# A change to a kernel

A Trainium2 kernel in raw Bass. Each change is traced through the code before it is run; then its result is given, and at the end why.

## The inputs

From the reference program:

~~~python
D_MODEL = 1024
BATCH = 1
SEQ = 512
DEPTH = 2
DEC_BATCH = 8
DEC_SEQ = 16
PAST_LEN = 256
CHUNK = 64
HEAD_DIM = 64
N_MLSTM_HEADS = 4
N_ATT_HEADS = 8
N_POOL_GROUPS = 4
POOL_GROUP_DIM = 64
POOL_WINDOWS = (2, 4, 8, 16)
POOL_HIST = 15
D_MLSTM = N_MLSTM_HEADS * HEAD_DIM
D_ATT = N_ATT_HEADS * HEAD_DIM
D_POOL = N_POOL_GROUPS * POOL_GROUP_DIM
D_MIX = D_MLSTM + D_ATT + D_POOL
N_IDX_HEADS = 4
D_IDX = 64
TOPK_MAX = 256
IDX_QBLK = 32
N_BUCKETS = 32
MAX_DISTANCE = 128
D_FF = 2816
N_EXPERTS = 8
TOP_K = 2
D_FF_EXPERT = 1408
N_DENSE = (DEPTH + 1) // 2
N_MOE = DEPTH // 2
D_IN = 4 * D_MLSTM + 2 * N_MLSTM_HEADS + 3 * D_ATT + N_IDX_HEADS * D_IDX + D_IDX + N_IDX_HEADS + D_POOL
FORGET_BIAS = 3.0
EPS = 1e-6
kernel_name = 'hybrid_streaming_mlstm_dsa_pool_step'
_drawn_inputs = setup_inputs
def setup_inputs(seed: int = 0) -> dict:
    key = jax.random.key(seed)
    keys = list(jax.random.split(key, 40))
    counter = [0]
    def nrm(shape, scale=1.0):
        k = keys[counter[0]]
        counter[0] += 1
        return jax.random.normal(k, shape, jnp.float32) * scale
    D = D_MODEL
    inputs = {
        'x_prompt': nrm((BATCH, SEQ, D)),
        'x_sample': nrm((DEC_BATCH, DEC_SEQ, D)),
        'c_prompt': nrm((BATCH, D)),
        'c_sample': nrm((DEC_BATCH, D)),
        'cache_k': nrm((DEPTH, DEC_BATCH, PAST_LEN, N_ATT_HEADS, HEAD_DIM)),
        'cache_v': nrm((DEPTH, DEC_BATCH, PAST_LEN, N_ATT_HEADS, HEAD_DIM)),
        'cache_kidx': nrm((DEPTH, DEC_BATCH, PAST_LEN, D_IDX)),
        'state_C': nrm((DEPTH, DEC_BATCH, N_MLSTM_HEADS, HEAD_DIM, HEAD_DIM), 0.5),
        'state_n': nrm((DEPTH, DEC_BATCH, N_MLSTM_HEADS, HEAD_DIM)),
        'state_m': nrm((DEPTH, DEC_BATCH, N_MLSTM_HEADS)),
        'state_pool': nrm((DEPTH, DEC_BATCH, POOL_HIST, D_POOL)),
        'rel_bias': nrm((N_BUCKETS, N_ATT_HEADS), 0.5),
        'norm_g': 1.0 + nrm((DEPTH, 2, D), 0.02),
        'w_ada': nrm((DEPTH, D, 6 * D), 0.5 * D ** -0.5),
        'b_ada': nrm((DEPTH, 6 * D), 0.02),
        'w_in': nrm((DEPTH, D, D_IN), D ** -0.5),
        'b_gates': jnp.concatenate([nrm((DEPTH, N_MLSTM_HEADS), 0.1),
                                    FORGET_BIAS + nrm((DEPTH, N_MLSTM_HEADS), 0.1)], axis=-1),
        'w_pool': nrm((DEPTH, N_POOL_GROUPS, POOL_GROUP_DIM, POOL_GROUP_DIM), POOL_GROUP_DIM ** -0.5),
        'pool_scale': 1.0 + nrm((DEPTH, D_POOL), 0.02),
        'w_out': nrm((DEPTH, D_MIX, D), D_MIX ** -0.5),
        'w1': nrm((N_DENSE, D, D_FF), D ** -0.5),
        'w3': nrm((N_DENSE, D, D_FF), D ** -0.5),
        'w2': nrm((N_DENSE, D_FF, D), D_FF ** -0.5),
        'w_router': nrm((N_MOE, D, N_EXPERTS), D ** -0.5),
        'b_router': nrm((N_MOE, N_EXPERTS), 0.01),
        'we1': nrm((N_MOE, N_EXPERTS, D, D_FF_EXPERT), D ** -0.5),
        'we3': nrm((N_MOE, N_EXPERTS, D, D_FF_EXPERT), D ** -0.5),
        'we2': nrm((N_MOE, N_EXPERTS, D_FF_EXPERT, D), D_FF_EXPERT ** -0.5),
        'final_g': 1.0 + nrm((D,), 0.02),
    }
    return inputs
def setup_inputs(seed=0):
    import zlib
    import numpy as np
    out = dict(_drawn_inputs(seed))
    spreads = {}
    factors = {'pool_scale': 4.941, 'b_router': 5.067, 'final_g': 2.933}
    for name, (base, spread) in spreads.items():
        noise = np.random.default_rng([zlib.crc32(name.encode()), seed]).standard_normal(out[name].shape)
        drawn = base * np.exp(spread * noise) if base else spread * noise
        out[name] = __import__('jax').numpy.asarray(drawn.astype(out[name].dtype))
    for name, factor in factors.items():
        out[name] = (out[name] * factor).astype(out[name].dtype)
    return out
~~~

## The kernel

This version passes the check below. Parts that the changes do not touch are left out, as marked.

~~~python
import math
from contextlib import ExitStack
import numpy as np
import concourse.bass as bass
from concourse import mybir
P = 128
D = 1024
KD = D // P
TP = 512
NB, TS = 8, 16
T = TP + NB * TS
NT = T // P
NTP = TP // P
DEPTH = 2
# ... lines 15 to 23 left out
FE = 1408
NF = FE // P
NE = 8
RIDERS = 32
PASS = P + RIDERS
LEAST_RIDDEN = LEAST_PLAIN = 3
LEAST_PASSES = NE
MOST_RIDDEN = (2 * T - NE) // PASS + NE
MOST_PASSES = MOST_RIDDEN + LEAST_RIDDEN
MAX_PASSES = MOST_PASSES + 1
HALF = T // 2
# ... lines 35 to 37 left out
MARK = -3e38
# ... lines 39 to 44 left out
NSLOT = 4
SLOT = 2816
REGION = 16384
SCRATCH = 4684
# ... lines 49 to 52 left out
ADA_FIRST = 8
# ... lines 54 to 78 left out
TRIPS_AT, RIDDEN_TRIPS_AT = 31, 30
# ... lines 80 to 88 left out
RESIDUALS_BEFORE = {"out0": 0, "dense": 8, "out1": 24}
# ... lines 90 to 107 left out
    half, exact = NBUK // 2, NBUK // 4
# ... lines 109 to 127 left out
    def add(self, name, n=1):
# ... lines 129 to 132 left out
        if self.i is None or name not in self.step:
            return c
        return self.i * self.step[name] + (c - self.first * self.step[name])
    def enter(self, i, steps, first=0):
        self.i, self.step, self.first = i, steps, first
# ... lines 138 to 163 left out
def build(nc, a, c, o, d):
# ... lines 165 to 171 left out
    AX = mybir.AxisListType.X
    ctx = ExitStack()
    with ctx:
        def sb(name, shape):
            return ctx.enter_context(nc.sbuf_tensor(name, shape, F32))
        def sem(name):
            return ctx.enter_context(nc.semaphore(name))
        def along(ap, axis, n):
            u = ap.unsqueeze(axis)
            s = list(u.shape)
            s[axis] = n
            return u.broadcast_to(s)
        XT = sb("residual_t", [P, KD, T])
        MOD = sb("modulation_t", [P, DEPTH, 6 * KD, 1 + NB])
        VEC = sb("vectors_t", [P, 2 * P])
        ident = sb("ident", [P, P])
# ... lines 188 to 201 left out
        TABLE = ctx.enter_context(nc.sbuf_tensor("token_table", [P, 2, MAX_PASSES], I32))
        PASSES = ctx.enter_context(nc.sbuf_tensor("passes", [1, 32], I32))
        IDX = ctx.enter_context(nc.sbuf_tensor("pass_tokens", [P, 2], I32))
        NOTE = ctx.enter_context(nc.sbuf_tensor("wait_carriers", [P, 2], F32))
        CT9 = sb("conditions_t", [P, KD, 32])
        SUM4 = sb("group_sums", [P, 1 + NB])
        hidden_memory = nc.sbuf_tensor("hidden_t", [P, KD, T], F32)
        HT = hidden_memory.__enter__()
        scratch_memory = nc.sbuf_tensor("scratch", [P, SCRATCH], F32)
        TMP = scratch_memory.__enter__()
        mix_memory = nc.sbuf_tensor("mix_t", [P, KD, T], F32)
        MIX = mix_memory.__enter__()
# ... lines 214 to 216 left out
        REG = region_memory.__enter__()
# ... lines 218 to 221 left out
        def carver(t):
            at = [0]
            def carve(*shape, parts=P):
                n = int(np.prod(shape))
                v = t[0:parts, at[0]:at[0] + n]
                at[0] += n
                assert at[0] <= t.shape[1], at[0]
                names = "abcd"[:len(shape)]
                if len(shape) > 1:
                    v = v.rearrange(f"p ({' '.join(names)}) -> p {' '.join(names)}",
                                    **{k: s for k, s in zip(names[1:], shape[1:])})
                return v
            return carve
        HTf = HT[:, :, :].rearrange("p k t -> p (k t)")
# ... lines 236 to 251 left out
        _, DENSE_PRODUCT, _, SG = r(NF, HALF), r(NF, HALF), r(2, SLOT), r(2, HALF)
        r = carver(REG)
        _, _, _, PRODUCT, SGM = r(FE), r(6, FE), r(2 * NF, P), r(FE), r(FE)
        SGM_RIDERS, PRODUCT_RIDERS = r(RIDER_COLS), r(RIDER_COLS)
        h = carver(HTf)
        GR, YB = h(D), h(D)
        HRB = carver(MIX[:, :, :].rearrange("p k t -> p (k t)"))(NT, D)
# ... lines 259 to 264 stand in the diff
        GATE_DIAGONALS = r(2, NT, P)
        r = carver(REG)
        XIN, CIN, ROWS = r(NT, D), r(D, parts=1 + NB), r(2, P)
# ... lines 268 to 280 left out
        MQM, CPR, CTP = g(2, NB, P), g(MH, HD, parts=HD + 1), g(2, HD + 1)
# ... lines 282 to 292 left out
        QM, _, RL = MQM, g(2 * NB * P + 512), g(2, TP)
# ... lines 294 to 315 left out
        NTS, _ = g(P), g(2 * TP)
# ... lines 317 to 319 left out
        XGS, DENSE_XGS = (x.rearrange("p (k t) -> p k t", k=KD) for x in (REG[:, 3400:3400 + KD * P], TMP[:, 3072:3072 + KD * P]))
        g = carver(REG[:, 13312:])
        SS, SQ, DENSE_NTS, DIAG, NT2 = g(T), g(T), g(P), g(NT, P), g(2, TP)
        ROOTS = DIAG.rearrange("p t j -> p (t j)")
        ROOT, SQUARES, TOKEN_ROOT = (VEC[:, 160 + NT * i:160 + NT * (i + 1)] for i in range(3))
# ... lines 325 to 339 stand in the diff
        scratch_memory.__exit__(None, None, None)
        hidden_memory.__exit__(None, None, None)
        lower_memory = nc.sbuf_tensor("hidden_lower_parts", [P, KD, T], F32R)
        ZL = lower_memory.__enter__()
# ... lines 344 to 347 left out
        _, HI_IN_SCRATCH = z(SCRATCH - 3 * FE), z(3, FE)
        upper_memory = nc.sbuf_tensor("upper_parts", [P, KD, T], F32R)
        ZH = upper_memory.__enter__()
# ... lines 351 to 359 left out
        _, HI_IN_REGION, ACTH, ACTL = r(FE), r(6, FE), r(NF, P), r(NF, P)
# ... lines 361 to 363 left out
        MIXH, OUT_WHI = r(KD, T), r(2, KD * 256)
        MIXL = ZH
# ... lines 366 to 377 left out
        ctx.enter_context(nc.sbuf_tensor("before_expert_lower", [P, before_ring], F32))
        ERL = ctx.enter_context(nc.sbuf_tensor("expert_lower", [P, NPLACE, FE], F32R))
        ctx.enter_context(nc.sbuf_tensor("after_expert_lower", [P, NSLOT * SLOT + REGION - NPLACE * FE], F32))
        PS = ctx.enter_context(nc.psum_tensor("banks", [P, 8, 512], F32))
        for_act, for_dve = sem("banks_for_act"), sem("banks_for_dve")
        act_drained, dve_drained = sem("act_drained"), sem("dve_drained")
        stage_done = sem("stage_done")
        act_link, dve_link = sem("act_link"), sem("dve_link")
# ... lines 386 to 391 left out
        squares_ready, squares_added, residual_ready = sem("squares_ready"), sem("squares_added"), sem("residual_ready")
        root_ready, diag_ready = sem("root_ready"), sem("diag_ready")
        scaled_ready, modulated = sem("scaled_ready"), sem("modulated")
        sample_modulated = sem("sample_modulated")
# ... lines 396 to 416 left out
        k_rows_out = [sem("k_rows_out0"), sem("k_rows_out1")]
# ... lines 418 to 424 stand in the diff
        gathered_in, tokens_copied, tokens_known = sem("gathered_in"), sem("tokens_copied"), sem("tokens_known")
# ... lines 426 to 428 left out
        rows_turned, rows_rounded, rows_split = sem("rows_turned"), sem("rows_rounded"), sem("rows_split")
        product_turned, moe_product_rounded, product_split = sem("product_turned"), sem("moe_product_rounded"), sem("product_split")
        down_summed, moe_y_ready = sem("down_summed"), sem("moe_y_ready")
        riders_in, riders_turned, riders_ready = sem("riders_in"), sem("riders_turned"), sem("riders_ready")
# ... lines 433 to 440 left out
        moe_y_out, spare_filled = sem("moe_y_out"), sem("spare_filled")
# ... lines 442 to 448 left out
        before = [1] * ADA_FIRST
# ... lines 450 to 465 left out
        tiles = lambda t: slice(t * P, (t + 1) * P)
        halves = lambda half: slice(half * HALF, (half + 1) * HALF)
        SAMPLE = slice(TP, T)
        sel_at = lambda t: P * t * (t + 1) // 2
        def mod(l, i, k):
            return MOD[:, l, i * KD + k, :]
# ... lines 472 to 591 left out
        def _(pool):
            def load(s, *pairs):
                for dst, src in pairs:
                    pool.dma_start(dst, src).then_inc(s, 16)
# ... lines 596 to 619 left out
            for l in range(DEPTH):
# ... lines 621 to 674 left out
                after(f"sample_att{l}")
                load(pool_in,
# ... lines 677 to 682 stand in the diff
                           else o["new_k_sample"][l, :, :, :, :].rearrange("b t h d -> (b t) (h d)"))
                    load(k_rows_out[t % 2], (dst, KOUT[:, t, :]))
# ... lines 685 to 688 left out
                     (o["new_pool_prompt"][l, 0, :, :], PUO[P - HIST:P, 0, :]))
                for b in range(NB):
# ... lines 691 to 716 stand in the diff
                    def gather_riders():
                        pool.indirect_dma_start(GR_RIDERS[0:RIDERS, :], None, d["h_rows"],
                                                bass.IndirectOffsetOnAxis(ap=IDX[0:RIDERS, 1:2], axis=0),
                                                bounds_check=T - 1).then_inc(riders_in, 16)
                    def store_y(at, ready):
                        pool.wait_ge(moe_y_ready, ready)
                        pool.dma_start(y_of[at, 0:P, :].rearrange("i p n -> p (i n)"), YB[:, :]).then_inc(moe_y_out, 16)
                    def store_riders(at, ready):
                        pool.wait_ge(rider_y_ready, ready)
# ... lines 726 to 746 stand in the diff
                    with pool.Fori(0, ridden) as i:
                        steady(i, True)
                        store_riders(bass.ds(i, 1), i + 1)
                    for more in range(2):
                        steady(ridden + more, False)
                        store_riders(bass.ds(ridden + more, 1), ridden + (more + 1))
                    with pool.Fori(ridden + 2, trips) as i:
# ... lines 754 to 760 stand in the diff
                    after(f"ffn{l}")
                    for t in range(NT):
                        for dst, slot in ((YA, SLOT1), (YC, SLOT2)):
                            pool.indirect_dma_start(
                                dst[:, t, :], None, d["y_rows"],
                                bass.IndirectOffsetOnAxis(ap=slot[:, t:t + 1], axis=0),
                                bounds_check=MAX_PASSES * PASS - 1).then_inc(pair_in[t], 16)
# ... lines 768 to 772 left out
        def _(pe):
            n = Tally()
            holder = [None] * 8
            signals = {"act": (for_act, act_drained), "dve": (for_dve, dve_drained)}
            release = [False]
            def wait(s, value):
                pe.wait_ge(s, value)
            def take(s, inc=1):
                wait(s, n.add(s.name, inc))
            def claim(*banks):
                for b in banks:
                    if holder[b]:
                        wait(*holder[b])
                        holder[b] = None
            def hand(ins, who, *banks):
                ready, drained = signals[who]
                ins.then_inc(ready, 1)
                done = (drained, n.add(drained.name))
                for b in banks:
                    holder[b] = done
                return done
            def mm(out, lhsT, rhs, first, last):
                return nc.tensor.matmul(out, lhsT, rhs, start=first, stop=last)
            def tr(out, in_):
                k = in_.shape[0]
                return nc.tensor.transpose(out, in_, ident[0:k, 0:k])
# ... lines 799 to 896 left out
            def spread_roots():
                claim(6, 7)
                take(diag_ready)
                hand(mm(PS[:, 6, :], ones[:, :], DIAG[:, 0:NTP, :].rearrange("p t j -> p (t j)"), True, True), "dve", 6)
                hand(mm(PS[:, 7, 0:P], ones[:, :], DIAG[:, NTP, :], True, True), "dve", 7)
# ... lines 902 to 920 left out
            for l in range(DEPTH):
# ... lines 922 to 1233 left out
                def out_products(m, ks):
# ... lines 1235 to 1241 left out
                    for k in ks:
# ... lines 1243 to 1245 left out
                        begin, _ = product(PS[:, b, 0:HALF], w, [x[:, k, 0:HALF] for x in (MIXH, MIXL)], k == 0, k == KD - 1)
                        _, ins = product(PS[:, b + 1, 0:HALF], w, [x[:, k, HALF:] for x in (MIXH, MIXL)], k == 0, k == KD - 1)
# ... lines 1248 to 1259 left out
                out_products(0, MIXED)
                wait(pool_in, 48 * (l + 1))
# ... lines 1262 to 1267 stand in the diff
                    claim(4 + k)
                    hand(pool_products(k, slice(0, TP), PS[:, 4 + k, :]), "act", 4 + k)
# ... lines 1270 to 1288 left out
                    n.add(weights_in[(q + j) % NSLOT].name, 16)
                q += OUT_CHUNKS
# ... lines 1291 to 1346 stand in the diff
                    release[0] = False
                    ridden = pe.value_load(PASSES[0:1, RIDDEN_TRIPS_AT:RIDDEN_TRIPS_AT + 1],
                                           min_val=LEAST_RIDDEN - 2, max_val=MOST_RIDDEN - 2)
                    trips = pe.value_load(PASSES[0:1, TRIPS_AT:TRIPS_AT + 1], min_val=LEAST_PASSES - 2, max_val=MOST_PASSES - 2)
# ... lines 1351 to 1362 left out
                    def turn_rows(half, bank):
# ... lines 1364 to 1369 left out
                        ins.then_inc(rows_turned, 1)
# ... lines 1371 to 1625 left out
        def _(act):
            n = Tally()
            def take(s, inc=1):
                act.wait_ge(s, n.add(s.name, inc))
            def func(out, in_, f, **kw):
                return nc.scalar.activation(out, in_, f, **kw)
            def copy(out, in_):
                return func(out, in_, ACT.Copy)
            def drained(ins):
                ins.then_inc(act_drained, 1)
            def link(ins):
                ins.then_inc(act_link, 1)
                take(act_link)
            def also(s):
                act.drain().then_inc(s, 1)
# ... lines 1641 to 1718 left out
            def modulate(k, gain, shift, at=slice(0, TP)):
                take(scaled_ready)
                func(HT[:, k, at], NT2[:, k % 2, 0:at.stop - at.start], ACT.Identity, scale=gain, bias=shift)\
                    .then_inc(modulated, 1)
                n.add("modulated")
# ... lines 1724 to 1734 left out
            for l in range(DEPTH):
# ... lines 1736 to 1953 left out
                stage(f"out{l}")
# ... lines 1955 to 1972 stand in the diff
                        take(for_act)
                        drained(copy(kept_rows(unit), PS[:, 4 + (2 * NT + u) % 4, :].rearrange("p (k c) -> p k c", c=P)))
                    stage(f"route{l}")
                if l % 2:
                    ridden = act.value_load(PASSES[0:1, RIDDEN_TRIPS_AT:RIDDEN_TRIPS_AT + 1],
                                            min_val=LEAST_RIDDEN - 2, max_val=MOST_RIDDEN - 2)
                    trips = act.value_load(PASSES[0:1, TRIPS_AT:TRIPS_AT + 1], min_val=LEAST_PASSES - 2, max_val=MOST_PASSES - 2)
                    riders = Tally()
                    place = 0
                    def upper(columns):
# ... lines 1983 to 1986 left out
                        copy(expert_upper(at)[:, 0:columns], ER[:, at, 0:columns]).then_inc(expert_rounded, 1)
# ... lines 1988 to 1990 left out
                    def turned_riders(bank):
                        act.wait_ge(riders_turned, riders.add("riders_turned"))
                        copy(XR[:, :, :].rearrange("p k t -> p (k t)"), PS[:, bank, 0:KD * RIDERS]).then_inc(riders_ready, 1)
# ... lines 1994 to 2146 left out
        def _(dve):
            n = Tally()
            v = nc.vector
            def take(s, inc=1):
                dve.wait_ge(s, n.add(s.name, inc))
            def link(ins):
                ins.then_inc(dve_link, 1)
                take(dve_link)
            def drained(ins, then_read=False):
                ins.then_inc(dve_drained, 1)
                k = n.add("dve_drained")
                if then_read:
                    dve.wait_ge(dve_drained, k)
            def also(s):
                dve.drain().then_inc(s, 1)
# ... lines 2162 to 2164 left out
            def copy(out, in_):
                return v.tensor_copy(out, in_)
            def tt(out, x, y, op):
                return v.tensor_tensor(out, x, y, op)
            def stt(out, x, s, y, op0, op1):
                return v.scalar_tensor_tensor(out=out, in0=x, scalar=s, in1=y, op0=op0, op1=op1)
# ... lines 2171 to 2192 left out
            def inverse_roots():
                take(root_ready)
                link(v.reciprocal(ROOT, ROOT))
                tt(DIAG[:, :, :], along(ident[:, :], 1, NT), along(ROOT, 2, P), ALU.mult).then_inc(diag_ready, 1)
            def roots_used():
                also(dve_drained)
                n.add("dve_drained")
                also(dve_drained)
                n.add("dve_drained")
# ... lines 2202 to 2214 left out
            def scale(k, at=slice(0, TP), roots=None):
                if k >= 2:
                    take(modulated)
                tt(NT2[:, k % 2, 0:at.stop - at.start], XT[:, k, at], (PS[:, 6, :] if roots is None else roots)[:, at], ALU.mult)                    .then_inc(scaled_ready, 1)
            def scaled():
                take(modulated, 2)
# ... lines 2221 to 2230 left out
            def sample_vectors(l, i):
                return along(MOD[:, l, i * KD:(i + 1) * KD, 1:], 3, TS)
            for l in range(DEPTH):
# ... lines 2234 to 2549 left out
                def lower(j):
                    take(weights_rounded)
                    tt(WRL[:, (at + j) % NSLOT, 0:KD * 256], WR[:, (at + j) % NSLOT, 0:KD * 256],
                       OUT_WHI[:, j % 2, :].bitcast(F32), ALU.subtract).then_inc(weights_split, 1)
                def lower_of_mix(k):
                    take(mix_rounded)
                    tt(MIXL[:, k, :], MIX[:, k, :], MIXH[:, k, :].bitcast(F32), ALU.subtract).then_inc(mix_split, 1)
                def sample_windows():
# ... lines 2558 to 2570 left out
                    for k in range(2):
                        ins = tt(out[:, k], out[:, k], U[:, k, :, HIST:end], ALU.subtract)
                    ins.then_inc(pooled_ready, 1)
                for k in range(2):
# ... lines 2575 to 2581 stand in the diff
                take(for_dve)
                drained(copy(KIO[:, :, :], PS[:, 2, 0:NT * HD].rearrange("p (t d) -> p t d", t=NT)))
# ... lines 2584 to 2590 stand in the diff
                drained(copy(PUO[:, :, :], PS[:, 7, :].rearrange("p (i c) -> p i c", i=2)))
                also(small_rows_ready)
                for k in (6, 7):
                    lower_of_mix(k)
                for m in range(KD):
# ... lines 2596 to 2600 left out
                    rest = TP - HALF
                    stt(XT[:, m, 0:HALF], PS[:, b, 0:HALF], gate[:, 0:1], XT[:, m, 0:HALF], ALU.mult, ALU.add)
                    stt(XT[:, m, HALF:TP], PS[:, b + 1, 0:rest], gate[:, 0:1], XT[:, m, HALF:TP], ALU.mult, ALU.add)
                    drained(tt(by_batch(NTS[:, :]), by_batch(PS[:, b + 1, rest:HALF]), along(gate[:, 1:], 2, TS), ALU.mult), True)
                    tt(XT[:, m, SAMPLE], XT[:, m, SAMPLE], NTS[:, :], ALU.add).then_inc(residual_ready, 1)
                    dve.wait_ge(residual_ready, RESIDUALS_BEFORE[f"out{l}"] + m + 1)
                    if 0 < m < KD - 1:
                        add_squares(f"out{l}", m)
                    if m == KD - 2:
                        for s in range(2):
                            dve.wait_ge(k_rows_out[s], 16 * K_ROWS[s] * (l + 1))
                        dve.wait_ge(tok_out, 16 * TOK_OUTS * (l + 1))
                        if l == 0:
# ... lines 2614 to 2621 stand in the diff
                        return tt(by_sample(rows), by_sample(XT[:, :, SAMPLE]), sample_vectors(l, 4), ALU.mult)
                    if step == 1:
                        return tt(rows, rows, along(roots, 1, KD), ALU.mult)
# ... lines 2625 to 2648 stand in the diff
                    tt(E2[:, :], TT8[:, :, 1], TT8[:, :, 0], ALU.subtract).then_inc(pair_diff_ready, 1)
                    copy(RT8[:, :, 0], TT8[:, :, 0])
                    link(copy(RU8[:, :, 0], TT8[:, :, 1]))
# ... lines 2652 to 2667 left out
                    drained(copy(CNT[:, :], PS[:, 3, 64:64 + NE]), True)
# ... lines 2669 to 2695 left out
                    link(stt(PLAIN_SLOT[:, :, :], BEHIND[:, :, :], 0.0, PLAIN_SLOT[:, :, :], ALU.is_ge, ALU.mult))
                    link(tt(SLOT_OF[:, :, :], SLOT_OF[:, :, :], PLAIN_SLOT[:, :, :], ALU.add))
# ... lines 2698 to 2704 stand in the diff
                    link(v.reduce_sum(ETABF[:, :, :], ETAB[:, :, :, :], AX))
                    link(tt(ETABF[:, 0, :], ETABF[:, 0, :], ETABF[:, 1, :], ALU.add))
# ... lines 2707 to 2712 left out
                    copy(PASSES[:, RIDDEN_TRIPS_AT:TRIPS_AT + 1], TRIPSF[:, :])
                    copy(PASSES[:, 1:MOST_PASSES + 2], ETABF[:, 0, :])
# ... lines 2715 to 2736 stand in the diff
                                            min_val=LEAST_RIDDEN - 2, max_val=MOST_RIDDEN - 2)
                    trips = dve.value_load(PASSES[0:1, TRIPS_AT:TRIPS_AT + 1], min_val=LEAST_PASSES - 2, max_val=MOST_PASSES - 2)
# ... lines 2739 to 2749 left out
                    def lower_of_rows(half, bank):
                        take(rows_rounded)
                        ks = slice(4 * half, 4 * half + 4)
                        tt(XGL[:, ks, :].rearrange("p k t -> p (k t)"), PS[:, bank, :],
                           XGH[:, ks, :].rearrange("p k t -> p (k t)").bitcast(F32), ALU.subtract).then_inc(rows_split, 1)
                    def lower_of_product(part):
# ... lines 2756 to 2758 left out
                        tt(ACTL[:, fs, :].rearrange("p f t -> p (f t)"), PS[:, 4 + part, 0:end - first],
                           ACTH[:, fs, :].rearrange("p f t -> p (f t)").bitcast(F32), ALU.subtract).then_inc(product_split, 1)
# ... lines 2761 to 2832 left out
                    stage(f"ffn{l}")
                    def normalise_rows(t):
# ... lines 2835 to 2840 stand in the diff
                    for t in range(NT):
# ... lines 2842 to 2846 left out
                        tt(by_rows, by_rows, XT[:, :, tiles(t)], ALU.add).then_inc(tokens_summed, 1)
# ... lines 2848 to 2851 left out
                def lower_hidden(k):
                    take(hidden_rounded)
                    tt(XL[:, k, :], HT[:, k, 0:HALF], XH[:, k, :].bitcast(F32), ALU.subtract).then_inc(hidden_split, 1)
# ... lines 2855 to 2954 left out
~~~

## The check

Each version is built for the chip and then run in the instruction-level simulator with its race detector on. The run must end, and the outputs must be finite and agree with the reference within bounds. A version can fail by a data race, a semaphore race, a deadlock, NaN or inf, wrong values, a read of memory that it has not written, or a refusal by the build. The simulator fills memory that was never written with NaN and refuses most reads of bytes that still belong to an earlier tile. The race detector takes semaphore waits and drains, with what follows from them, as order. Queue order serves between TensorE's matmuls and transposes, except in the row-tile case below; on another engine it does not order a compute instruction's write after an earlier compute instruction's read, whatever the distance. It also counts as data races, when nothing orders them, two engines on one PSUM bank and 32-partition quadrant, reads included; two matmuls from different row tiles of one tiling mode into one bank and quadrant; and two Pool instructions in which different Q7 cores both read or both write the same 16 partitions, the cores being counted from each operand's start partition. A wait on an engine's compute instruction covers its earlier compute instructions. Most reads of SBUF or PSUM bytes last written under another tensor's name are refused, padding included.

## Change 1, to the kernel above

~~~diff
--- before.py
+++ after.py
@@ -259,6 +259,8 @@
         r = carver(MIX[:, :, :].rearrange("p k t -> p (k t)"))
         _, XR, ACTR, GR_RIDERS, YB_RIDERS = r(2 * KD, P), r(KD, RIDERS), r(3, P), r(D), r(D // 4)
         GATE_ROWS, GATES_SPREAD = h(2, D), h(KD, P)
+        h = carver(HTf)
+        SHIFT_ROWS, _, SHIFT_SPREAD = h(2, D), h(2, D), h(KD, P)
         FINAL_ROW = SEL[:, 0:D]
         r = carver(REG)
         YA, YC = r(NT, D), r(NT, D)
@@ -325,15 +327,17 @@
         g = carver(TMP)
         RLG, RM1, RM2, RMK = g(NT, 16), g(NT, 16), g(NT, 16), g(NT, 8)
         TT8, RT8, RU8, E2, GA, GB = g(NT, 8), g(NT, 8), g(NT, 8), g(NT), g(NT), g(NT)
-        BRB, WRT, BEFORE, PNUM, TOKF = g(NE), g(KD, 32), g(P), g(MOST_PASSES + 1, parts=1), g(NT)
+        BRB, WRT, BEFORE, PNUM, TOKF = g(NE), g(KD, NE), g(P), g(MOST_PASSES + 1, parts=1), g(NT)
+        SNUM, PFIRST, WRT_GAINED, LOGIT_SHIFTS = g(PASS), g(MAX_PASSES + 1), g(KD, NE), g(NT, NE)
         MS, MSUM, SLOT_OF, S12 = g(NT, NE), g(NT + 1, NE), g(NT, NE), g(2, NT)
         S1F, S2F = S12[:, 0, :], S12[:, 1, :]
-        LOGT, SNUM, PFIRST, REST = g(T), g(PASS), g(MAX_PASSES + 1), g(2, NT)
+        REST = g(2, NT)
         REACHED, OF_PASS, OF_REST = g(2, NT, MAX_PASSES + 1), g(2, NT, MAX_PASSES), g(2, NT, PASS)
         CNT, OVER, BEYOND = g(NE), g(NE), g(NE)
         OF_KIND, CUM, OFF, PASSES_OF = g(2, NE), g(2, NE), g(2, NE), g(2)
         BEHIND, STEPS, PLAIN_SLOT = g(NT, NE), g(NT, NE), g(NT, NE)
         ETAB, ETABF, TRIPSF = g(2, MOST_PASSES + 1, NE, parts=1), g(2, MOST_PASSES + 1, parts=1), g(2, parts=1)
+        GAIN_DIAGONALS = TMP[:, SCRATCH - KD * P:].rearrange("p (k c) -> p k c", k=KD)
         region_memory.__exit__(None, None, None)
         ring_memory.__exit__(None, None, None)
         mix_memory.__exit__(None, None, None)
@@ -418,7 +422,9 @@
         router_in, pair_diff_ready, pair_exp_ready = sem("router_in"), sem("pair_diff_ready"), sem("pair_exp_ready")
         silu_ready, ffn_act_ready = sem("silu_ready"), sem("ffn_act_ready")
         h_rows_ready, h_rows_out = sem("h_rows_ready"), sem("h_rows_out")
-        logits_out, one_hots_ready, table_ready = sem("logits_out"), sem("one_hots_ready"), sem("table_ready")
+        router_gains_ready, sample_gained, rows_scaled = sem("router_gains_ready"), sem("sample_gained"), sem("rows_scaled")
+        shift_rows_ready, final_row_in = sem("shift_rows_ready"), sem("final_row_in")
+        one_hots_ready, table_ready = sem("one_hots_ready"), sem("table_ready")
         masks_ready, slots_ready = sem("masks_ready"), sem("slots_ready")
         gates_summed, ups_summed = sem("gates_summed"), sem("ups_summed")
         silu_made, product_made = sem("silu_made"), sem("product_made")
@@ -677,6 +683,12 @@
                      (PHI[:, :, :], a["state_pool"][l, :, :, :].rearrange("b t (k c) -> (b t) k c", c=P)),
                      (WP[0:HD, :, :], a["w_pool"][l, 0::2, :, :].rearrange("k c d -> c k d")),
                      (WP[HD:P, :, :], a["w_pool"][l, 1::2, :, :].rearrange("k c d -> c k d")))
+                if l % 2:
+                    load(router_in,
+                         (WRT[:, :, :], a["w_router"][l // 2, :, :].rearrange("(k p) e -> p k e", p=P)),
+                         (BRB[:, :], a["b_router"][l // 2:l // 2 + 1, :].broadcast_to([P, NE])),
+                         (BEFORE[:, :], c["before"]), (PNUM[:, :], c["pass_numbers"]), (TOKF[:, :], c["token_ids"]),
+                         (SNUM[:, :], c["slot_numbers"]), (PFIRST[:, :], c["pass_firsts"]))
                 for t in range(NT):
                     pool.wait_ge(k_rows_ready, l * NT + t + 1)
                     dst = (o["new_k_prompt"][l, 0, tiles(t), :, :].rearrange("t h d -> t (h d)") if t < NTP
@@ -691,26 +703,21 @@
                     load(tok_out, (o["new_pool_sample"][l, b, :, :], PUO[(b + 1) * TS - HIST:(b + 1) * TS, 1, :]))
                 if l % 2:
                     after(f"out{l}")
-                    load(router_in,
-                         (WRT[:, :, 0:NE], a["w_router"][l // 2, :, :].rearrange("(k p) e -> p k e", p=P)),
-                         (BRB[:, :], a["b_router"][l // 2:l // 2 + 1, :].broadcast_to([P, NE])),
-                         (BEFORE[:, :], c["before"]), (PNUM[:, :], c["pass_numbers"]), (TOKF[:, :], c["token_ids"]),
-                         (SNUM[:, :], c["slot_numbers"]), (PFIRST[:, :], c["pass_firsts"]),
-                         (FINAL_ROW, a["final_g"].rearrange("(one n) -> one n", one=1).broadcast_to([P, D])))
+                    pool.wait_ge(shift_rows_ready, 1)
                     for t in range(NT):
-                        pool.wait_ge(h_rows_ready, t + 1)
+                        for half in range(2):
+                            at = slice(half * TP, (half + 1) * TP)
+                            pool.wait_ge(rows_scaled, 2 * t + half + 1)
+                            nc.gpsimd.tensor_tensor(HRB[:, t, at], HRB[:, t, at], SHIFT_ROWS[:, t // NTP, at], ALU.add)\
+                                .then_inc(h_rows_ready, 1)
+                        pool.wait_ge(h_rows_ready, 2 * t + 2)
                         load(h_rows_out if t < NTP else moe_y_out, (d["h_rows"][tiles(t), :], HRB[:, t, :]))
-                    pool.wait_ge(table_ready, 1)
-                    pool.wait_ge(h_rows_out, 16 * NTP)
-                    pool.wait_ge(moe_y_out, 16)
-                    ridden = pool.value_load(PASSES[0:1, RIDDEN_TRIPS_AT:RIDDEN_TRIPS_AT + 1],
-                                             min_val=LEAST_RIDDEN - 2, max_val=MOST_RIDDEN - 2)
-                    trips = pool.value_load(PASSES[0:1, TRIPS_AT:TRIPS_AT + 1], min_val=LEAST_PASSES - 2, max_val=MOST_PASSES - 2)
                     y_of = d["y_rows"].rearrange("(i p) n -> i p n", p=PASS)
-                    def gather(at, known):
-                        nc.gpsimd.tensor_copy(IDX[:, :], TABLE[:, :, at].rearrange("p r i -> p (r i)")).then_inc(tokens_copied, 1)
+                    def know(columns, at, known):
+                        nc.gpsimd.tensor_copy(IDX[:, columns], TABLE[:, columns, at].rearrange("p r i -> p (r i)")).then_inc(tokens_copied, 1)
                         pool.wait_ge(tokens_copied, known)
                         nc.gpsimd.tensor_tensor(NOTE[:, 0:1], ident[:, 0:1], ident[:, 0:1], ALU.add).then_inc(tokens_known, 1)
+                    def gather():
                         pool.indirect_dma_start(GR[:, :], None, d["h_rows"],
                                                 bass.IndirectOffsetOnAxis(ap=IDX[:, 0:1], axis=0),
                                                 bounds_check=T - 1).then_inc(gathered_in, 16)
@@ -726,21 +733,34 @@
                         for g in range(4):
                             pool.dma_start(y_of[at, P:, 256 * g:256 * (g + 1)].rearrange("i p n -> p (i n)"),
                                            YB_RIDERS[32 * g:32 * (g + 1), :]).then_inc(rider_y_out, 16)
-                    for first in range(3):
-                        if first:
-                            pool.wait_ge(tokens_known, first)
-                            pool.wait_ge(rows_turned, 2 * first)
-                            pool.wait_ge(riders_turned, first)
-                        gather(slice(first, first + 1), first + 1)
+                    pool.wait_ge(table_ready, 1)
+                    pool.wait_ge(h_rows_out, 16 * NTP)
+                    pool.wait_ge(moe_y_out, 16)
+                    know(slice(0, 1), slice(0, 1), 1)
+                    gather()
+                    pool.wait_ge(table_ready, 2)
+                    know(slice(1, 2), slice(0, 1), 2)
+                    gather_riders()
+                    load(final_row_in, (FINAL_ROW, a["final_g"].rearrange("(one n) -> one n", one=1).broadcast_to([P, D])))
+                    ridden = pool.value_load(PASSES[0:1, RIDDEN_TRIPS_AT:RIDDEN_TRIPS_AT + 1],
+                                             min_val=LEAST_RIDDEN - 2, max_val=MOST_RIDDEN - 2)
+                    trips = pool.value_load(PASSES[0:1, TRIPS_AT:TRIPS_AT + 1], min_val=LEAST_PASSES - 2, max_val=MOST_PASSES - 2)
+                    for first in (1, 2):
+                        pool.wait_ge(tokens_known, first + 1)
+                        pool.wait_ge(rows_turned, 2 * first)
+                        pool.wait_ge(riders_turned, first)
+                        know(slice(0, 2), slice(first, first + 1), first + 2)
+                        gather()
                         gather_riders()
                     def steady(i, ridden_gather):
-                        pool.wait_ge(tokens_known, i + 3)
+                        pool.wait_ge(tokens_known, i + 4)
                         pool.wait_ge(rows_turned, i * 2 + 6)
                         if ridden_gather:
                             pool.wait_ge(riders_turned, i + 3)
                         else:
                             pool.wait_ge(riders_in, ridden * 16 + 48)
-                        gather(bass.ds(i + 3, 1), i + 4)
+                        know(slice(0, 2), bass.ds(i + 3, 1), i + 5)
+                        gather()
                         if ridden_gather:
                             gather_riders()
                         store_y(bass.ds(i, 1), i * 2 + 4)
@@ -754,7 +774,7 @@
                         steady(i, False)
                     store_y(bass.ds(trips, 1), trips * 2 + 4)
                     store_y(bass.ds(trips + 1, 1), trips * 2 + 6)
-                    pool.wait_ge(tokens_known, trips + 3)
+                    pool.wait_ge(tokens_known, trips + 4)
                     pool.wait_ge(moe_y_out, trips * 16 + 48)
                     pool.wait_ge(rider_y_out, ridden * 64 + 144)
                     nc.gpsimd.tensor_tensor(NOTE[:, 0:1], ident[:, 0:1], ident[:, 0:1], ALU.add)
@@ -1262,6 +1282,13 @@
                 claim(6)
                 for k in range(2):
                     ins = tr(PS[:, 6, k * NB * HIST:(k + 1) * NB * HIST], PHI[:, k, :])
+                if l % 2:
+                    take(router_in, 112)
+                    take(router_gains_ready)
+                    for kind in range(2):
+                        for k in range(KD):
+                            columns = SHIFT_SPREAD[:, k, :] if kind else MOD[:, l, 3 * KD + k, 0:1].broadcast_to([P, P])
+                            ins = mm(PS[:, 6, 256 + kind * NE:256 + (kind + 1) * NE], columns, WRT[:, k, :], k == 0, k == KD - 1)
                 hand(ins, "dve", 6)
                 take(pooled_ready)
                 for k in range(2):
@@ -1291,56 +1318,63 @@
                 pe.drain().then_inc(weights_used, 1)
                 release[0] = False
                 sums_of_squares(f"out{l}")
+                if l % 2:
+                    wait(residual_ready, RESIDUALS_BEFORE[f"out{l}"] + KD)
+                    wait(router_gains_ready, 2)
+                    claim(1)
+                    for t in range(NT):
+                        if t == NTP:
+                            take(sample_gained)
+                        for k in range(KD):
+                            ins = mm(PS[:, 1, t * NE:(t + 1) * NE], XT[:, k, tiles(t)] if t < NTP else XGS[:, k, :],
+                                     WRT_GAINED[:, k, :] if t < NTP else WRT[:, k, :], k == 0, k == KD - 1)
+                    hand(ins, "dve", 1)
                 stage(f"out{l}")
-                spread_roots()
+                if l % 2 == 0:
+                    spread_roots()
                 if l % 2:
-                    take(router_in, 128)
-                    claim(0, 1)
-                    for k in range(KD):
-                        wait(modulated, 4 * KD + k + 1)
-                        at = slice(32 * (k % 4), 32 * (k % 4 + 1))
-                        mm(PS[at, 0, :], WRT[:, k, :], HT[:, k, 0:TP], k < 4, k >= 4)
-                    wait(sample_modulated, 6)
-                    for k in range(KD):
-                        at = slice(32 * (k % 4), 32 * (k % 4 + 1))
-                        ins = mm(PS[at, 1, 0:P], WRT[:, k, :], HT[:, k, SAMPLE], k < 4, k >= 4)
-                    hand(ins, "act", 0, 1)
-                    def turn_hidden(t):
+                    for u, b in enumerate((2, 3, 6, 7)):
+                        kind, half = divmod(u, 2)
+                        claim(b)
+                        for j in range(4):
+                            k = 4 * half + j
+                            columns = SHIFT_SPREAD[:, k, :] if kind else MOD[:, l, 3 * KD + k, 0:1].broadcast_to([P, P])
+                            ins = mm(PS[:, b, tiles(j)], columns, ident[:, :], True, True)
+                        hand(ins, "act", b)
+                    def turn_gained(t):
                         for half in range(2):
                             b = 4 + (2 * t + half) % 4
                             claim(b)
-                            for k in range(4):
-                                ins = tr(PS[:, b, tiles(k)], HT[:, 4 * half + k, tiles(t)])
+                            for j in range(4):
+                                k = 4 * half + j
+                                if t < NTP:
+                                    ins = mm(PS[:, b, tiles(j)], XT[:, k, tiles(t)], GAIN_DIAGONALS[:, k, :], True, True)
+                                else:
+                                    ins = tr(PS[:, b, tiles(j)], XGS[:, k, :])
                             hand(ins, "act", b)
-                    turn_hidden(0)
-                    take(logits_out)
-                    claim(2)
-                    for t in range(NT):
-                        ins = mm(PS[:, 2, t * NE:(t + 1) * NE], LOGT[:, tiles(t)], SUM4[:, 0:NE], True, True)
-                    hand(ins, "dve", 2)
-                    turn_hidden(1)
-                    turn_hidden(2)
+                    turn_gained(0)
+                    turn_gained(1)
                     take(masks_ready)
                     claim(3)
                     mm(PS[:, 3, 0:NT * NE], BEFORE[:, :], MS[:, :, :].rearrange("p t e -> p (t e)"), True, False)
                     mm(PS[:, 3, 0:NT * NE], ones[:, :], MSUM[:, 0:NT, :].rearrange("p t e -> p (t e)"), False, True)
                     hand(mm(PS[:, 3, 64:64 + NE], ones[:, :], MSUM[:, NT, :], True, True), "dve", 3)
-                    turn_hidden(3)
-                    turn_hidden(4)
+                    for t in range(2, NT):
+                        turn_gained(t)
                     for u, (t, half) in enumerate(EARLY_ROWS):
                         b = 4 + (2 * NT + u) % 4
                         claim(b)
                         for j in range(4):
                             ins = tr(PS[:, b, tiles(j)], XT[:, 4 * half + j, tiles(t)])
                         hand(ins, "act", b)
-                    take(one_hots_ready)
-                    claim(0, 1)
                     for b, rest in enumerate((slice(0, P), slice(P, PASS))):
+                        take(one_hots_ready)
+                        claim(b)
                         for i in range(2):
                             for t in range(NT):
                                 ins = mm(PS[0:rest.stop - rest.start, b, 0:MAX_PASSES], OF_REST[:, i, t, rest], OF_PASS[:, i, t, :],
                                          i == t == 0, i == 1 and t == NT - 1)
-                    hand(ins, "dve", 0, 1)
+                        hand(ins, "dve", b)
                     stage(f"route{l}")
                 if l % 2:
                     holder[:] = [None] * 8
@@ -1955,18 +1989,17 @@
                 if l == 0:
                     upper_of_dense(0, 2)
                 if l % 2:
-                    for k in range(KD):
-                        modulate(k, mod(l, 4, k)[:, 0:1], mod(l, 3, k)[:, 0:1])
-                if l % 2:
-                    take(for_act)
-                    copy(LOGT[:, 0:TP], PS[:, 0, :])
-                    drained(copy(LOGT[:, TP:], PS[:, 1, 0:P]))
-                    also(logits_out)
+                    for u, b in enumerate((2, 3, 6, 7)):
+                        kind, half = divmod(u, 2)
+                        take(for_act)
+                        drained(copy(SHIFT_ROWS[:, kind, half * TP:(half + 1) * TP], PS[:, b, :]))
+                    also(shift_rows_ready)
                     for t in range(NT):
                         for half in range(2):
                             take(for_act)
-                            drained(copy(HRB[:, t, half * TP:(half + 1) * TP], PS[:, 4 + (2 * t + half) % 4, :]))
-                        also(h_rows_ready)
+                            drained(func(HRB[:, t, half * TP:(half + 1) * TP], PS[:, 4 + (2 * t + half) % 4, :], ACT.Identity,
+                                         scale=ROOT[:, t:t + 1]))
+                            also(rows_scaled)
                     take(pair_diff_ready)
                     func(E2[:, :], E2[:, :], ACT.Exp).then_inc(pair_exp_ready, 1)
                     for u, unit in enumerate(EARLY_ROWS):
@@ -2575,7 +2608,9 @@
                     ins = copy(by_batch(POOL_ROWS[:, k, :]), PUS[:, k, :, HIST:])
                 ins.then_inc(pool_rows_ready, 1)
                 if l % 2:
-                    v.memset(WRT[:, :, :], 0.0)
+                    by_token = lambda i: along(MOD[:, l, i * KD:(i + 1) * KD, 1:], 3, TS)
+                    copy(SHIFT_SPREAD.rearrange("p k (b t) -> p k b t", t=TS), by_token(3)).then_inc(router_gains_ready, 1)
+                    tt(GAIN_DIAGONALS, along(ident[:, :], 1, KD), along(MOD[:, l, 4 * KD:5 * KD, 0], 2, P), ALU.mult)
                 lower(0)
                 for k in range(6):
                     lower_of_mix(k)
@@ -2584,7 +2619,13 @@
                 take(for_dve)
                 for k in range(2):
                     ins = copy(PUS[:, k, :, 0:HIST], PS[:, 6, k * NB * HIST:(k + 1) * NB * HIST].rearrange("p (b t) -> p b t", b=NB))
+                if l % 2:
+                    dve.wait_ge(router_in, 112)
+                    tt(LOGIT_SHIFTS[:, 0:NTP, :], along(PS[:, 6, 256:256 + NE], 1, NTP), along(BRB[:, :], 1, NTP), ALU.add)
+                    ins = tt(LOGIT_SHIFTS[:, NTP, :], PS[:, 6, 256 + NE:256 + 2 * NE], BRB[:, :], ALU.add)
                 drained(ins, True)
+                if l % 2:
+                    tt(WRT_GAINED[:, :, :], WRT[:, :, :], along(MOD[:, l, 4 * KD:5 * KD, 0], 2, NE), ALU.mult).then_inc(router_gains_ready, 1)
                 sample_windows()
                 lower(1)
                 take(for_dve)
@@ -2614,8 +2655,13 @@
                             lower_of_dense(0, 0)
                             lower_of_dense(0, 1)
                 if l % 2:
-                    tt(by_sample(XGS), by_sample(XT[:, :, SAMPLE]), sample_vectors(l, 4), ALU.mult)
-                inverse_roots()
+                    tt(by_sample(XGS), by_sample(XT[:, :, SAMPLE]), sample_vectors(l, 4), ALU.mult).then_inc(sample_gained, 1)
+                    for x in (RLG, RT8, RU8):
+                        v.memset(x[:, :, :], MARK)
+                    take(root_ready)
+                    link(v.reciprocal(ROOT, ROOT))
+                else:
+                    inverse_roots()
                 stage(f"out{l}")
                 def sample_step(step, rows, roots):
                     if step == 0:
@@ -2625,24 +2671,12 @@
                     return tt(by_sample(HT[:, :, SAMPLE]), by_sample(rows), sample_vectors(l, 3), ALU.add)
                 if l == 0:
                     lower_of_dense(0, 2)
-                take(for_dve)
+                if l % 2 == 0:
+                    take(for_dve)
                 if l % 2:
-                    for k in range(KD):
-                        scale(k)
-                        if k == 2:
-                            take(for_dve)
-                            link(sample_step(1, XGS, PS[:, 7, 0:P]))
-                        if k == 3:
-                            sample_step(2, XGS, None).then_inc(sample_modulated, 1)
-                    scaled()
-                    roots_used()
-                if l % 2:
-                    dve.wait_ge(router_in, 128 * (l // 2 + 1))
-                    for x in (RLG, RT8, RU8):
-                        link(v.memset(x[:, :, :], MARK))
                     take(for_dve)
-                    drained(tt(RLG[:, :, 0:NE], PS[:, 2, 0:NT * NE].rearrange("p (t e) -> p t e", t=NT),
-                               along(BRB[:, :], 1, NT), ALU.add), True)
+                    drained(tt(RLG[:, :, 0:NE], PS[:, 1, 0:NT * NE].rearrange("p (t e) -> p t e", t=NT), along(ROOT, 2, NE), ALU.mult), True)
+                    link(tt(RLG[:, :, 0:NE], RLG[:, :, 0:NE], LOGIT_SHIFTS[:, :, :], ALU.add))
                     for t in range(NT):
                         ins = v.max(TT8[:, t, :], RLG[:, t, 0:NE])
                     link(ins)
@@ -2698,7 +2732,16 @@
                     tt(RM1[:, :, 0:NE], SLOT_OF[:, :, :], RM2[:, :, NE:], ALU.mult)
                     link(tt(RM1[:, :, NE:], SLOT_OF[:, :, :], RMK[:, :, :], ALU.mult))
                     v.reduce_sum(S1F[:, :], RM1[:, :, 0:NE], AX)
-                    v.reduce_sum(S2F[:, :], RM1[:, :, NE:], AX)
+                    link(v.reduce_sum(S2F[:, :], RM1[:, :, NE:], AX))
+                    link(tt(REACHED[:, :, :, :], along(S12[:, :, :], 3, MAX_PASSES + 1),
+                            along(along(PFIRST[:, :], 1, NT), 1, 2), ALU.is_ge))
+                    tt(OF_PASS[:, :, :, :], REACHED[:, :, :, 0:MAX_PASSES], REACHED[:, :, :, 1:], ALU.subtract)
+                    link(v.reduce_sum(REST[:, :, :], REACHED[:, :, :, 1:], AX))
+                    tt(OF_PASS[:, :, :, :], OF_PASS[:, :, :, :], along(along(TOKF[:, :], 1, 2), 3, MAX_PASSES), ALU.mult)
+                    link(stt(REST[:, :, :], REST[:, :, :], -float(PASS), S12[:, :, :], ALU.mult, ALU.add))
+                    for rest in (slice(0, P), slice(P, PASS)):
+                        tt(OF_REST[:, :, :, rest], along(along(SNUM[:, rest], 1, NT), 1, 2),
+                           along(REST[:, :, :], 3, rest.stop - rest.start), ALU.is_equal).then_inc(one_hots_ready, 1)
                     for kind in range(2):
                         ins = tt(ETAB[:, kind, :, :], along(CUM[0:1, kind, :], 1, MOST_PASSES + 1), along(PNUM[:, :], 2, NE), ALU.is_le)
                     link(ins)
@@ -2715,22 +2758,16 @@
                     copy(SLOT1[:, :], S1F[:, :])
                     copy(SLOT2[:, :], S2F[:, :])
                     also(slots_ready)
-                    link(tt(REACHED[:, :, :, :], along(S12[:, :, :], 3, MAX_PASSES + 1),
-                            along(along(PFIRST[:, :], 1, NT), 1, 2), ALU.is_ge))
-                    tt(OF_PASS[:, :, :, :], REACHED[:, :, :, 0:MAX_PASSES], REACHED[:, :, :, 1:], ALU.subtract)
-                    link(v.reduce_sum(REST[:, :, :], REACHED[:, :, :, 1:], AX))
-                    link(stt(REST[:, :, :], REST[:, :, :], -float(PASS), S12[:, :, :], ALU.mult, ALU.add))
-                    tt(OF_REST[:, :, :, :], along(along(SNUM[:, :], 1, NT), 1, 2), along(REST[:, :, :], 3, PASS), ALU.is_equal)
-                    link(tt(OF_PASS[:, :, :, :], OF_PASS[:, :, :, :], along(along(TOKF[:, :], 1, 2), 3, MAX_PASSES), ALU.mult))
-                    also(one_hots_ready)
+                    take(for_dve)
+                    drained(copy(TABLE[:, 0, :], PS[:, 0, 0:MAX_PASSES]))
+                    also(table_ready)
+                    take(for_dve)
+                    drained(copy(TABLE[0:RIDERS, 1, :], PS[0:RIDERS, 1, 0:MAX_PASSES]))
+                    also(table_ready)
                     take(pair_exp_ready)
                     link(v.tensor_scalar(GA[:, :], E2[:, :], 1.0, None, ALU.add))
                     link(v.reciprocal(GA[:, :], GA[:, :]))
                     link(tt(GB[:, :], GA[:, :], E2[:, :], ALU.mult))
-                    take(for_dve)
-                    copy(TABLE[:, 0, :], PS[:, 0, 0:MAX_PASSES])
-                    drained(copy(TABLE[0:RIDERS, 1, :], PS[0:RIDERS, 1, 0:MAX_PASSES]))
-                    also(table_ready)
                     stage(f"route{l}")
                 if l % 2:
                     ridden = dve.value_load(PASSES[0:1, RIDDEN_TRIPS_AT:RIDDEN_TRIPS_AT + 1],
@@ -2835,6 +2872,7 @@
                         take(token_root_ready)
                         link(v.reciprocal(TOKEN_ROOT[:, t:t + 1], TOKEN_ROOT[:, t:t + 1]))
                         stt(YA[:, t, :], YA[:, t, :], TOKEN_ROOT[:, t:t + 1], FINAL_ROW, ALU.mult, ALU.mult).then_inc(y_rows_ready, 1)
+                    dve.wait_ge(final_row_in, 16)
                     for i, gate in enumerate((GA, GB)):
                         ins = tt(GATE_DIAGONALS[:, i, :, :], along(ident[:, :], 1, NT), along(gate[:, :], 2, P), ALU.mult)
                     ins.then_inc(diagonals_ready, 1)
~~~

### Trace

1. Hunks in order.
 - HTf: a second carver gives SHIFT_ROWS 0..2048 and SHIFT_SPREAD 4096..5120.
 - TMP: WRT shrinks, LOGT goes, WRT_GAINED, LOGIT_SHIFTS and the tail view GAIN_DIAGONALS arrive.
 - Semaphores: router_gains_ready, sample_gained, rows_scaled, shift_rows_ready, final_row_in added; logits_out removed.
 - Pool: router loads move before the k_rows loop; Pool adds shifts to HRB; IDX columns are filled separately; tokens_known and tokens_copied shift by one.
 - PE: shift-logit products into bank 6 columns 256..272; logits into bank 1; shift rows in banks 2, 3, 6, 7; gained rows in 4..7; one-hots split over banks 0 and 1.
 - ACT: no modulation after `stage(f"out{l}")` in layer 1; SHIFT_ROWS copies, then root-scaled HRB copies.
 - DVE: SHIFT_SPREAD, diagonals, LOGIT_SHIFTS, WRT_GAINED, earlier memsets, logits times ROOT, one-hots earlier, two table increments, a final_row_in wait.

2. Does TMP fit, and does the tail view overlap the carve? MOST_RIDDEN = 1272//160 + 8 = 15, MOST_PASSES = 18, MAX_PASSES = 19. RLG to GB end at 415, BRB 423, WRT 487, BEFORE 615, PNUM 634, TOKF 639, SNUM 799, PFIRST 819, WRT_GAINED 883, LOGIT_SHIFTS 923. MS, MSUM, SLOT_OF, S12 reach 1061, REST 1071, REACHED 1271, OF_PASS 1461, OF_REST 3061, the counts 3085, then 3135, 3255, ETAB 3559, ETABF 3597, TRIPSF 3599. GAIN_DIAGONALS starts at 4684-1024 = 3660, so the two are disjoint. GA and GB, needed at the end, lie below 460, where HI_IN_SCRATCH begins.

3. Could the earlier writes land on live bytes? The old code already memset TMP 423..679 at the SHIFT_SPREAD point on DVE, so that part was free. The carves for 679..819, 3660..4684 and HTf 4096..5120 during the out stage are left out; nothing printed puts a live buffer there. DENSE_XGS overlaps the diagonals, but those are written only where `l % 2`.

4. Router count: seven pairs give 7*16 = 112, matching `take(router_in, 112)` and the DVE wait. FINAL_ROW, the eighth, has its own semaphore, awaited at 16 before the final rows. Nothing printed still waits for 128.

5. Can bank 6 deadlock or lose sums? PE transposes PHI, then takes router_gains_ready at 1. DVE posts it on the SHIFT_SPREAD copy, ahead of `lower(0)` and of its own bank 6 take, so there is no cycle. Transposes fill columns 0..240. Kind 0 runs k = 0..7 into 256..264 and only then does kind 1 start in 264..272. The Trainium skill says `first_mm` clears written bits and not data, so finished results survive. DVE reads PSUM as one input of each add and the drain is one for one hand.

6. Logits. PE waits `residual_ready` to 24+8 = 32, router_gains_ready 2 and sample_gained 1. For t=0 it multiplies XT by WRT_GAINED; for t=3 the same; for t=4 it multiplies XGS, already gained, by WRT. DVE forms product * ROOT + (shift·W + b), which equals the former router of `x*root*gain + shift`. ROOT[:,t] is token-per-partition, as DIAG = ident*ROOT shows. Groups in bank 1 follow one another, and `claim(1)` waits for the previous holder.

7. Removed pairs. spread_roots (two dve hands), diag_ready, roots_used (two drains) and two for_dve takes leave layer 1 together. The modulated and scaled_ready tallies lose both sides, and PE's fixed waits on modulated and sample_modulated are deleted. DVE then takes bank 1, bank 3, bank 0, bank 1, the order in which PE hands them. Each has one drain.

8. Does ACT read ROOT safely? `link(v.reciprocal(ROOT, ROOT))` completes before DVE's `stage`, and ACT reads after its own. The body of stage is left out, but ACT's value_load of PASSES right after `stage(f"route{l}")` has only that call between it and DVE's PASSES writes, in a version that passes; it must therefore join the engines. GAIN_DIAGONALS has no increment of its own, but router_gains_ready 2 comes from a later DVE instruction and covers it.

9. Rows. For u = 0..3 PE fills 2, 3, 6, 7 and ACT drains 2, 3, 6, 7. Then t=0 uses 4, 5; t=1 uses 6, 7; t=4 uses 4, 5; each is claimed. `columns.T @ ident` puts shift[c] in every row. The prompt diagonal product gives x*gain transposed, and the sample transpose gives XGS. ACT scales by a [P,1] ROOT operand, a form ACTIVATE accepts. Masks use bank 3 only after its claim.

10. Pool adds. For t=0 rows_scaled is awaited at 1 and 2, for t=2 at 5 and 6, for t=4 at 9 and 10; ACT posts one per half. All operands are SBUF at the same partitions, so each Q7 core stays on its own 16. The store waits `h_rows_ready` at 2t+2. SHIFT_ROWS index t//4 is 0,0,0,0,1. GR overwrites SHIFT_ROWS only after the last wait of 10 on Pool's own adds. GR_RIDERS overlays HRB, but h_rows_out 64 and moe_y_out 16 are awaited first.

11. Does splitting IDX race? `know` for column 0 makes counts 1, column 1 makes 2. The gather DMA reads column 0 while column 1 is written, which are distinct bytes. The second NOTE write follows `wait_ge(tokens_copied, 2)`, whose copy comes after the first NOTE write, so that wait covers it. Trips first = 1, 2 wait tokens_known 2, 3 and know 3, 4. Steady i=0 waits 4 and knows 5; a middle i=4 waits 8 and knows 9; after the last trip the count is trips+4, as the final wait asks. IDX reuse waits rows_turned and riders_turned (or the full riders_in total), so earlier gathers have finished. TABLE's unwritten rider partitions were copied by the old gather too, through `TABLE[:, :, at]`, and the base passes, so their fill must be in a left-out line.

12. One-hots. S2F is linked before REACHED; the REST reduction's link covers the OF_PASS subtract before the in-place multiply; the stt link covers that multiply before the first one_hots_ready. PE bank 0 reads OF_REST 0..128 at count 1, bank 1 reads 128..160 at count 2. DVE reads bank 0 while PE writes bank 1: different banks. PASSES is written before table_ready, which Pool awaits to 2 before value_load.

13. XGS now lives until turn_gained(4). Early-row copies by ACT write XT, a tensor of its own, so they cannot overwrite it. Expert loads sit in left-out lines, though XGS was already live past `stage(out)` before.

14. The riskiest new access is ACT's ROOT read, closed by the linked reciprocal before stage. The placement of SHIFT_SPREAD and GAIN_DIAGONALS rests partly on left-out carves. No printed line yields a fault, so the forecast is a pass, with that residual doubt.

Verdict before the run: it passes the check (chance of passing: 77 in 100).

### Result

The version passed the check. It also gave the right result on a Trainium2 chip.

## Why change 1 passed

A near version failed with a data race:

~~~text
RaceCondition: Single-core race (core 0)
READ(scratch) without proper synchronization with prior op WRITE(scratch) which is DVE instruction #1472, but this READ is only synchronized with DVE instructions through #1471.
Prior Instruction I-20347 : DVE TensorReduce wait:S[dve_link]>=475 out=[dt.float32@scratch_set+1051:[[4684, 128], [1, 5]]] in=[dt.float32@scratch_set+80:[[4684, 128], [16, 5], [1, 8]]] op=AluOpType.add axis=AxisListType.X 
[cut]
~~~

From that version to this one:

~~~diff
--- before.py
+++ after.py
@@ -2733,5 +2733,5 @@
                     link(tt(RM1[:, :, NE:], SLOT_OF[:, :, :], RMK[:, :, :], ALU.mult))
                     v.reduce_sum(S1F[:, :], RM1[:, :, 0:NE], AX)
-                    v.reduce_sum(S2F[:, :], RM1[:, :, NE:], AX)
+                    link(v.reduce_sum(S2F[:, :], RM1[:, :, NE:], AX))
                     link(tt(REACHED[:, :, :, :], along(S12[:, :, :], 3, MAX_PASSES + 1),
                             along(along(PFIRST[:, :], 1, NT), 1, 2), ALU.is_ge))
~~~

The likeliest place to break is the one-hot work moved ahead of the `ETAB` work. Before the change, `link(ins)` after `ETAB` stood between `v.reduce_sum(S2F[:, :], RM1[:, :, NE:], AX)` and the read of `S12` by `REACHED`. After the move the reader comes next, and `link(v.reduce_sum(S2F[:, :], RM1[:, :, NE:], AX))` closes it: `dve_link` is posted when the S2F reduction completes and taken before `REACHED` starts.

The near version lacked exactly that link. Its message gives a TensorReduce writing scratch_set+1051, five elements, from +80 with step 16. The carve puts `RM1` at 80 and `S12` at 1051..1061, so I-20347 is the `S1F` reduction. The reader's name is cut; it is likely the `REACHED` comparison over `along(S12[:, :, :], 3, MAX_PASSES + 1)`. The link sits on S2F yet covers S1F, by the checker's rule that a wait on an engine's compute instruction covers its earlier compute instructions.

That this read needs synchronization with the write comes from the message, with a skill page agreeing: the Trainium skill's VectorE page says the DRAIN after an op does not make a same-engine read-after-write safe. What the near version would do on a chip is not run.

The trace in hindsight. The forecast was right. Step 12 decided it: "S2F is linked before REACHED". It did not say that the link also covers S1F, the write that the message names. Step 14 ranked ACT's ROOT read riskiest instead.

Step 3 is false in "679..819": `WRT_GAINED` and `LOGIT_SHIFTS` are also written in the out stage, at 819..883 and 883..923, so the span is 679..923. It also leaves out the `BRB` load at 415..423 and the memsets of `RLG`, `RT8` and `RU8` at 0..80 and 320..400, which now come before `stage(f"out{l}")` as well.

The other sums recount: TRIPSF ends at 3599, the tail view starts at 3660, S12 at 1051..1061, router loads 112, residuals 32, final tokens_known trips + 4.

Steps 3, 8, 11 and 13 rested on left-out carves, the body of `stage`, TABLE's fill and expert loads; the passing run settles those doubts for the simulator, and the chip run gave the right result.

To carry over. When DVE work is moved earlier, check whether the link that formerly stood between a producer and its reader is still between them; one link on the last of several DVE writes covers the earlier ones.
